# A change to a kernel

A Trainium2 kernel in raw Bass. Each change is traced through the code before it is run; then its result is given, and at the end why.

## The inputs

From the reference program:

~~~python
D_MODEL = 1024
BATCH = 1
SEQ = 1024
DEPTH = 1
DEC_BATCH = 8
DEC_SEQ = 4
PAST_LEN = 4096
PAGE_SIZE = 128
N_META = 16
MIX_WIDTH = D_MODEL
GLA_HEADS = 4
GLA_DV = MIX_WIDTH // 2 // GLA_HEADS
GLA_DK = GLA_DV // 2
GLA_GATE_RANK = 16
GLA_TAU = 16.0
GLA_CHUNK = 64
MLA_HEADS = 8
MLA_DV = MIX_WIDTH // 2 // MLA_HEADS
MLA_NOPE = 64
MLA_ROPE = 32
MLA_Q_LORA = 384
MLA_KV_LORA = 256
MLA_SCALE = (MLA_NOPE + MLA_ROPE) ** -0.5
ROPE_BASE = 10000.0
Q_BLOCK = 128
D_FF = 2816
CONV_W = 3
DN_ALPHA = (2.0 * DEPTH) ** 0.25
DN_BETA = (8.0 * DEPTH) ** -0.25
NORM_EPS = 1e-5
NEG_INF = -1e30
IN_SIZES = (GLA_HEADS * GLA_DK, GLA_HEADS * GLA_DK, GLA_HEADS * GLA_DV, GLA_HEADS * GLA_DV,
            GLA_GATE_RANK, MLA_Q_LORA, MLA_KV_LORA, MLA_ROPE)
IN_OFFSETS = tuple(int(o) for o in np.cumsum(IN_SIZES)[:-1])
IN_COLS = int(sum(IN_SIZES))
V_START = 2 * GLA_HEADS * GLA_DK
V_END = V_START + GLA_HEADS * GLA_DV
kernel_name = 'hymba_gla_mla_deepnorm_step'
~~~

The reference program's inputs, by name, type and shape:

~~~text
x_prompt: float32 [1, 1024, 1024]
x_sample: float32 [8, 4, 1024]
cache_ckv: float32 [320, 128, 256]
cache_krope: float32 [320, 128, 32]
page_table: int32 [8, 32]
state_gla: float32 [8, 4, 64, 128]
state_conv: float32 [8, 2, 2816]
meta_tokens: float32 [16, 1024]
ln_emb_g: float32 [1024]
ln_emb_b: float32 [1024]
w_in: float32 [1024, 2224]
w_gate_up: float32 [16, 256]
b_gate: float32 [256]
gla_norm_g: float32 [128]
mla_q_norm_g: float32 [384]
mla_kv_norm_g: float32 [256]
w_uq: float32 [384, 768]
w_uk: float32 [256, 512]
w_uv: float32 [256, 512]
w_o: float32 [1024, 1024]
ln1_g: float32 [1024]
ln1_b: float32 [1024]
w_ffn_in: float32 [1024, 5632]
conv_w: float32 [3, 2816]
conv_b: float32 [2816]
w_down: float32 [2816, 1024]
ln2_g: float32 [1024]
ln2_b: float32 [1024]
~~~

## The kernel

This version passes the check below. Parts that the changes do not touch are left out, as marked.

~~~python
from contextlib import ExitStack
import numpy as np
import concourse.bass as bass
from concourse import mybir
ALU = mybir.AluOpType
ACT = mybir.ActivationFunctionType
AX = mybir.AxisListType
F32 = mybir.dt.float32
F32R = mybir.dt.float32r
I32 = mybir.dt.int32
P = 128
D = 1024
KC = D // P
SEQ = 1024
N_META = 16
DEC_B, DEC_T = 8, 4
NS = DEC_B * DEC_T
T = NS + N_META + SEQ
ROWS0 = NS + N_META
NT = 1 + SEQ // P
# ... lines 21 to 26 left out
MH, NOPE, ROPE, VD = 8, 64, 32, 64
QD = NOPE + ROPE
QL, KVL = 384, 256
MLA_SCALE = QD ** -0.5
DFF = 2816
# ... lines 32 to 43 left out
C_ID, C_COS, C_SIN, C_CM, C_SN, C_SEG = 0, 128, 272, 416, 544, 608
# ... lines 45 to 47 left out
def shape_constants():
# ... lines 49 to 51 left out
    half = ROPE // 2
# ... lines 53 to 77 left out
    w[:, SEQ:] = np.tile(c[0:32, C_CM:C_CM + 32], (4, 1))
    lane = (np.arange(P) % 8).astype(np.float32).reshape(P, 1)
    return c, g, s, w, lane
def build(nc, ins, outs):
    with ExitStack() as ctx:
        base = 16512
        limit = 229344 - base
        def at(name, shape, off, dt=F32):
            n = int(np.prod(shape[1:])) * 4
            assert off + n <= limit, (name, off, n, limit)
            return nc.alloc_sbuf_tensor_at(name, list(shape), dt, offset=base + off)
        def sem(name):
            return ctx.enter_context(nc.semaphore(name))
        ps = ctx.enter_context(nc.psum_tensor("ps", [P, 8, 512], F32))
# ... lines 92 to 101 left out
        E0 = 14688
# ... lines 103 to 156 left out
        def dve_settle(ins):
            steps["dve"] += 1
            ins.then_inc(dve_step, 1)
            nc.vector.wait_ge(dve_step, steps["dve"])
        def pool_settle(ins):
            steps["pool"] += 1
            ins.then_inc(pool_step, 1)
            nc.gpsimd.wait_ge(pool_step, steps["pool"])
        def act_settle(ins):
            steps["act"] += 1
            ins.then_inc(act_step, 1)
# ... lines 168 to 188 left out
        def load_x(sp, n):
# ... lines 190 to 193 left out
            if i == 0:
                sp.dma_start(xs[n % XS][0:NS, :], ins["x_sample"].rearrange("b t d -> (b t) d")).then_inc(x_loaded[n % XS], 16)
                sp.dma_start(xs[n % XS][NS:ROWS0, :], ins["meta_tokens"]).then_inc(x_loaded[n % XS], 16)
            else:
                sp.dma_start(xs[n % XS][:, :], ins["x_prompt"][0, P * (i - 1):P * i, :]).then_inc(x_loaded[n % XS], 16)
        def x_count(n):
            return 16 * (n // XS + 1) + (16 if AB_TILES[n] == 0 else 0)
        def load_w(sp, s):
# ... lines 202 to 204 left out
            sp.dma_start(w_raw[W_SLOT[s]][:, :, 0:n],
                         ins["w_in"][:, c:c + n].rearrange("(k p) n -> p k n", p=P)).then_inc(w_loaded[W_SLOT[s]], 16)
# ... lines 207 to 215 left out
        def sp_ab(sp):
            load_x(sp, 0)
            for t, name in ((lng, "ln_emb_g"), (lnb, "ln_emb_b")):
                sp.dma_start(t[:, :], ins[name].rearrange("(a d) -> a d", a=1).broadcast_to((P, D))).then_inc(gain_loaded, 16)
# ... lines 220 to 224 left out
            sp.dma_start(consts[:, P:C_N], ins["c_f32"][:, P:C_N]).then_inc(const_loaded, 16)
            sp.dma_start(gmask[:, :], ins["c_mask"]).then_inc(const_loaded, 16)
            sp.dma_start(kvg[:, :], ins["mla_kv_norm_g"].rearrange("(a d) -> a d", a=1).broadcast_to((P, KVL))).then_inc(const_loaded, 16)
# ... lines 228 to 231 left out
            sp.dma_start(lane[:, :], ins["c_lane"]).then_inc(const_loaded, 16)
            sp.dma_start(ptab[:, :], ins["page_table"].rearrange("b (w q) -> (b w) q", q=16)).then_inc(const_loaded, 16)
# ... lines 234 to 241 left out
            sp.dma_start(wgu[:, :], ins["w_gate_up"]).then_inc(gla_loaded, 16)
            sp.dma_start(scanm[:, :], ins["c_scan"]).then_inc(gla_loaded, 16)
# ... lines 244 to 455 left out
        def act_ab(act):
            act.dma_start(ident, ins["c_f32"][:, 0:P]).then_inc(ident_loaded, 16)
# ... lines 458 to 558 left out
        t_x = at("t_x", [P, 2, T], O_DECAY)
        t_b = at("t_b", [P, 2, T], O_DECAY + 8576)
        t_a = at("t_a", [P, 2, T], O_GATE)
        t_e = at("t_e", [P, 2, T], O_GATE + 8576)
        lane = at("lane", [P, 1], O_DECAY)
        ptab = at("ptab", [2 * DEC_B, 16], O_DECAY + 64, I32)
        pagef = at("pagef", [2 * DEC_B, 16, 8], O_DECAY + 128)
        row_at = at("row_at", [P, 2 * DEC_B, 4], 3520, I32)
        rope_at = at("rope_at", [P, 2 * DEC_B], 3776, I32)
        first_row = at("first_row", [P, 2 * DEC_B], 3840)
        scanm = at("scanm", [P, T], O_GATE + 8576)
        aT = at("aT", [RANK, T], O_GATE + 12864)
        wgu = at("wgu", [RANK, 256], 5440)
# ... lines 572 to 578 stand in the diff
        qbz = at("qbz", [P, 2, DEC_B, ROWS0], E0 + 14912)
        ogb = [at(f"ogb{i}", [P, 2, 2, GV], o) for i, o in enumerate((E0 + 17984, E0 + 47168))]
        sq_junk = at("sq_junk", [P, GV], E0 + 49216)
# ... lines 582 to 612 left out
        mult, add, sub = ALU.mult, ALU.add, ALU.subtract
        U_BANKS = ((2, 3, 7), (4, 5, 6))
        RUNS = ((0, NS, DEC_T), (NS, ROWS0, N_META), (ROWS0, T, CH))
# ... lines 616 to 618 left out
        def sp_c(sp):
            sp.wait_ge(group_done, last_group[7] + 1)
            for m in range(2):
                sp.dma_start(s_in[:, m, :, :], ins["state_gla"][:, 2 * m:2 * m + 2, :, :]
# ... lines 623 to 772 left out
        def dve_c(dve):
# ... lines 774 to 795 left out
            def states(i):
                for c in range(2):
# ... lines 798 to 801 left out
                    for m in range(2):
                        last = nc.vector.scalar_tensor_tensor(
                            out=sst[(n + 1) % 4][:, m, :], in0=sst[n % 4][:, m, :], scalar=ebl[:, m, 9 + n:10 + n],
                            in1=ps[:, 2 + c, P * m:P * m + P], op0=mult, op1=add)
# ... lines 806 to 829 left out
            for m in range(2):
                dve.wait_ge(u_done, m + 1)
                for b in range(DEC_B):
                    nc.vector.scalar_tensor_tensor(
                        out=s_in[:, m, b, :], in0=s_in[:, m, b, :], scalar=ebl[:, m, b:b + 1],
                        in1=ps[:, U_BANKS[m][b // 4], GV * (b % 4):GV * (b % 4) + GV], op0=mult, op1=add)
# ... lines 836 to 846 left out
        def pool_c(pool):
            for i in range(NT):
                r = rows(i)
                pool.wait_ge(osum_ready, i + 1)
                pool_settle(nc.gpsimd.tensor_scalar(orow[0:r, i % 2, 4:8], orow[0:r, i % 2, 0:4], 1.0 / GV, EPS, mult, add))
# ... lines 852 to 858 left out
            pool.wait_ge(state_ready, 2 + 16)
            pool.dma_start(outs["gla_prompt"][0].rearrange("(m h) d e -> (h d) m e", m=2),
# ... lines 861 to 870 stand in the diff
        v_tail = at("v_tail", [N_META, 512], E0 + 155584)
        w_uk = at("w_uk_sb", [P, 2, 512], E0 + 25600)
        w_uv_p = at("w_uv_p", [P, 2, 512], E0 + 29696)
        w_ukT = at("w_ukT", [NOPE, MH, 2, P], E0 + 161728)
# ... lines 875 to 881 stand in the diff
        mla_loaded = sem("mla_loaded")
        prep_done = sem("prep_done")
# ... lines 884 to 889 left out
        waiting = [("v", j) for j in range(SEQ // P)] + [("vt", 0)]
        blocks = [("kn", hp, b) for b in range(3) for hp in range(4)]
        reach = {("v", j): tile_of(NS + P * (j + 1)) for j in range(SEQ // P)}
# ... lines 893 to 914 left out
        def out_of_psum(eng, key):
            eng.wait_ge(prep_act, act_at[index[key] + 1])
            if dve_at[index[key] + 1]:
                eng.wait_ge(prep_dve, dve_at[index[key] + 1])
        def sp_d(sp):
            sp.wait_ge(group_done, len(groups))
            sp.dma_start(w_uk[:, :, :], ins["w_uk"].rearrange("(k p) n -> p k n", p=P)).then_inc(mla_loaded, 16)
            sp.wait_ge(u_done, 2)
            sp.dma_start(w_uv_p[:, :, :], ins["w_uv"].rearrange("(k p) n -> p k n", p=P)).then_inc(mla_loaded, 16)
            sp.wait_ge(state_ready, 2)
            sp.wait_ge(state_stored, 32)
            sp.dma_start(w_uq[:, :, :, :], ins["w_uq"].rearrange("(k p) (h d) -> p k h d", p=P, d=QD)).then_inc(mla_loaded, 16)
# ... lines 927 to 1111 left out
        def wait_group_out(eng, g):
            eng.wait_ge(pt_act, group_out_at[g][0])
            if group_out_at[g][1]:
                eng.wait_ge(pt_dve, group_out_at[g][1])
# ... lines 1116 to 1347 left out
        def slot_free(eng, z):
            if z == 0:
                eng.wait_ge(prep_done, index[("ckv", NT - 1)] + 1)
                eng.wait_ge(latent_stored, 96)
            if z == 1:
                eng.wait_ge(score_done, N_ATT)
            if z >= SLOTS:
                eng.wait_ge(spv_done, z - SLOTS + 1 + (z - SLOTS) // 8 + 1)
# ... lines 1356 to 1373 left out
        def sp_e(sp):
            sp.wait_ge(prep_done, index[("qn", 3, 2)] + 1)
            sp.dma_start(wide[:, :], ins["c_wide"]).then_inc(mla_loaded, 16)
# ... lines 1377 to 1379 left out
            sp.dma_start(w_uv[:, :, :], ins["w_uv"].rearrange("(k p) n -> p k n", p=P)).then_inc(mla_loaded, 16)
# ... lines 1381 to 1400 left out
        def wait_turn_out(eng, n):
            z, t = divmod(n, N_TURN)
            if turn_engine(n) == "act":
                eng.wait_ge(past_act, 4 * z + t // 2 + 1)
            else:
                eng.wait_ge(past_dve, 5 * z + t // 2 + 1)
# ... lines 1407 to 1496 left out
        def take_out(eng, copy, t, z, n):
            eng.wait_ge(past_turned, n + 1)
            if z >= 2:
                eng.wait_ge(ss_done, z - 2 + (z - 2) // 8 + 2)
# ... lines 1501 to 1559 left out
        def wo_low_part(dve, n):
            k = W_ORDER[n]
            dve.wait_ge(wo_high, n + 1)
            nc.vector.tensor_tensor(wo_lo[:, k, :], wo_raw[:, k, :], wo_hi(k).bitcast(F32), sub).then_inc(wo_split, 1)
# ... lines 1564 to 1572 left out
        def dve_e(dve):
            dve.wait_ge(o_out, N_JOBS)
            dve.wait_ge(latent_stored, 96)
            def maxes(k):
# ... lines 1577 to 1581 left out
                if s is None:
                    dve_settle(nc.vector.tensor_tensor(x, x, consts[:, C_SN + NS * g:C_SN + NS * g + NS], add))
# ... lines 1584 to 1596 left out
            def accumulate(k):
# ... lines 1598 to 1603 left out
                else:
                    last = nc.vector.scalar_tensor_tensor(out=l, in0=sst_m[:, k - 1, M_L:M_L + 1], scalar=a,
                                                          in1=sst_m[:, k, M_SUM:M_SUM + 1], op0=mult, op1=add)
# ... lines 1607 to 1611 left out
                else:
                    last = nc.vector.scalar_tensor_tensor(out=o, in0=o, scalar=a, in1=ps[:, 7, 0:KVL], op0=mult, op1=add)
# ... lines 1614 to 1620 left out
            for k in range(n + 1):
# ... lines 1622 to 1630 left out
                if k >= 1:
                    accumulate(k - 1)
                if k < n and s_steps[k][1] is not None and z + 1 < SETS:
# ... lines 1634 to 1644 stand in the diff
        wo_read = sem("wo_read")
        cat_high = sem("cat_high")
        cat_split = sem("cat_split")
        mix_done = sem("mix_done")
        h1_ready = sem("h1_ready")
        h1_stored = [sem(f"h1_stored{i}") for i in range(2)]
# ... lines 1651 to 1656 stand in the diff
        HALF = (T - FIRST_UP) // 2
        SUB = ((0, 266), (266, 264))
        N_META_UP = 4
# ... lines 1660 to 1663 left out
        def frows(i):
            return rows(F_TILES[i])
        def up_spans(i):
            if F_TILES[i]:
                return ((fcol(i), 0, P),)
            return ((FIRST_UP, 0, NS), (FIRST_UP + NS, FIRST_UP + NS, ROWS0))
        def sp_f(sp):
# ... lines 1671 to 1673 left out
            for t, name in ((lng, "ln1_g"), (lnb, "ln1_b")):
                sp.dma_start(t[:, :], ins[name].rearrange("(a d) -> a d", a=1).broadcast_to((P, D))).then_inc(gain_loaded, 16)
            for i in range(XS):
                sp.wait_ge(h_stored[i], 16 * (3 if i == 0 else 2))
            for i in range(NT):
                if i == 1:
                    sp.wait_ge(so_turned, 3)
                if i >= 2:
                    sp.wait_ge(h1_stored[i % 2], 16 * (i // 2))
                    sp.wait_ge(h1_turned, 2 * (i - 1))
                r = frows(i)
                sp.dma_start(hr[i % 2][0:r, :], h_res[fcol(i):fcol(i) + r, :]).then_inc(hr_loaded[i % 2], 16)
        def cat_hi(act, i):
            if i == 1:
                act.wait_ge(spv_done, N_S)
            if i >= 2:
                act.wait_ge(mix_done, 2 * (i - 1))
# ... lines 1691 to 1709 stand in the diff
            decode_out(act)
            for i in range(NT - 2):
                cat_hi(act, i + 2)
                h1_hi(i)
# ... lines 1714 to 1719 left out
        def dve_f(dve):
            for j in range(4, KC):
                wo_low_part(dve, j)
            def h1_lo(i):
                for h in range(2):
# ... lines 1725 to 1731 stand in the diff
                r = frows(i)
                x = hr[i % 2][0:r, :]
                dve.wait_ge(mix_done, 2 * (i + 1))
                dve.wait_ge(hr_loaded[i % 2], 16 * (i // 2 + 1))
                b = mix_bank(i)
                dve_settle(nc.vector.scalar_tensor_tensor(out=x, in0=x, scalar=ALPHA,
                                                          in1=ps[0:r, b:b + 2, :].rearrange("p b c -> p (b c)"),
                                                          op0=mult, op1=add))
                norm_stats(i, r, x).then_inc(stats_done, 1)
            def tile_norm(i):
                r = frows(i)
                dve.wait_ge(rstd_done, NT + i + 1)
                norm_apply(i, r, hr[i % 2][0:r, :]).then_inc(h1_ready, 1)
            cat_lo(dve, 1)
            dve.wait_ge(gain_loaded, 64)
            for i in range(NT - 1):
                tile_sum(i)
                if i + 2 < NT:
                    cat_lo(dve, i + 2)
# ... lines 1751 to 1762 stand in the diff
                k = W_ORDER[n]
                c = slice(512 * h, 512 * h + 512)
                return mm3(ps[:, mix_bank(i) + h, :], [x[i % 2][:, k, :] for x in (cs_hi, cs_lo)],
                           [wo_hi(k)[:, c], wo_lo[:, k, c]], n == 0, n == KC - 1)
            def first_mix():
                pe.wait_ge(cat_split, 1)
                for n in range(KC):
                    pe.wait_ge(wo_split, n + 1)
                    for h in range(2):
                        last = mix_part(0, n, h)
                        if n == KC - 1:
                            last.then_inc(mix_done, 1)
            def mix(i):
                pe.wait_ge(cat_split, i + 1)
                if i >= 2:
                    pe.wait_ge(stats_done, NT + i - 1)
                for h in range(2):
                    for n in range(KC):
                        last = mix_part(i, n, h)
                    last.then_inc(mix_done, 1)
                    if i == 1 and h == 0:
                        decode_values(pe)
            def turn(i):
                r = frows(i)
# ... lines 1787 to 1793 stand in the diff
                    last.then_inc(h1_turned, 1)
            def last_mix():
                i = NT - 1
                pe.wait_ge(cat_split, NT)
                for n in range(KC):
                    for h in range(2):
                        last = mix_part(i, n, h)
                        if n == KC - 1:
                            last.then_inc(mix_done, 1)
# ... lines 1803 to 1813 left out
            pe.wait_ge(h1_split, 2 * (NT - 1))
# ... lines 1815 to 1817 left out
        def pool_f(pool):
            for i in range(NT):
                r = frows(i)
                x = hr[i % 2][0:r, :]
# ... lines 1822 to 1824 left out
                pool.dma_start(h1_res[fcol(i):fcol(i) + r, :], x).then_inc(h1_stored[i % 2], 16)
# ... lines 1826 to 1828 left out
        a11, a21 = f_raw[0][:, :, 0, :], f_raw[0][:, :, 1, :]
        a12, a22 = f_raw[1][:, :, 0, :], f_raw[1][:, :, 1, :]
# ... lines 1831 to 1846 stand in the diff
        gap_lo = at("gap_lo", [P, 4, T], E0 + 162240)
        GAP = slice(FIRST_UP + HALF, T)
# ... lines 1849 to 1854 stand in the diff
        old_out = sem("old_out")
# ... lines 1856 to 1863 stand in the diff
        op_high = sem("op_high")
        op_split = sem("op_split")
# ... lines 1866 to 1870 left out
        ext_old = sem("ext_old")
        g_done = sem("g_done")
# ... lines 1873 to 1879 stand in the diff
        S_OF = (0, 2, 2, 3, 0, 4, 0)
        def product_count(c, q):
# ... lines 1882 to 1891 left out
        def quarter(x, j, n):
            c = FIRST_UP + HALF * n
            return x[:, 4 * j:4 * j + 4, c:c + HALF]
# ... lines 1895 to 1901 stand in the diff
        def load_unit(sp, c, h):
            w = ins["w_ffn_in"].rearrange("(k p) (u f) -> p k u f", p=P, u=2)
            for u in range(2):
                sp.dma_start(f_raw[h][:, :, u, :], w[:, 4 * h:4 * h + 4, u, bass.ds(c * P, P)]).then_inc(f_loaded[h], 16)
        def store_gated(sp, c):
# ... lines 1907 to 1917 stand in the diff
            with sp.Fori(1, FC - 1) as c:
                sp.wait_ge(s_done, 4 * c)
# ... lines 1920 to 1924 left out
            sp.wait_ge(h1_turned, 2 * NT)
# ... lines 1926 to 1928 left out
        def up_part(pe, u, b, h):
# ... lines 1930 to 1932 left out
            for k in range(4):
                last = mm3(ps[:, 3 * u + b, 0:n], [x[h][:, k, u, :] for x in (f_hi, f_lo)],
                           [x[:, 4 * h + k, c0:c0 + n] for x in (h1T_hi, h1T_lo)],
                           h == 0 and k == 0, h == 1 and k == 3)
            return last
        def pe_g(pe):
            for j in range(6):
                if j == 0:
                    pe.wait_ge(old_loaded, 16)
                    pe.wait_ge(stats_done, 2 * NT)
                for c in range(4 * j, min(4 * j + 4, FC)):
                    last = nc.tensor.transpose(ps[:, 6 + j // 3, 64 * (j % 3) + 16 * (c % 4):64 * (j % 3) + 16 * (c % 4) + 16],
                                               old_rows[:, P * c:P * c + P], ident[0:16, 0:16])
            last.then_inc(old_turned, 1)
            def product(c, q):
                pe.wait_ge(op_split, split_count(c, q))
                if T_READY[q]:
                    pe.wait_ge(t_split, T_READY[q])
# ... lines 1951 to 1960 left out
                for s, (c0, n) in enumerate(SUB):
                    for k in range(4):
                        (ah, al), (bh, bl) = (op_hi[q][:, k, :], op_lo[q][:, k, :]), b_part(q, h1T_hi, h1T_lo, k, c0, n)
# ... lines 1964 to 1969 left out
            pe.wait_ge(h1_split, 2 * NT)
# ... lines 1971 to 1980 left out
        def high(act, c, h):
            act.wait_ge(f_loaded[h], 32 * c + 32)
            nc.scalar.activation(f_hi[h][:, :, :, :], f_raw[h][:, :, :, :], ACT.Copy).then_inc(op_high, 1)
        def op_high_part(act, c, q):
            if q in (0, 4, 6):
                act.wait_ge(f_loaded[0 if q == 0 else 1], 32 * c + 32)
            else:
                act.wait_ge(s_done, 4 * c - 4 + S_OF[q])
            nc.scalar.activation(op_hi[q][:, :, :], OP_OF[q], ACT.Copy).then_inc(op_high, 1)
# ... lines 1990 to 1999 left out
        def act_g(act):
            act.wait_ge(old_turned, 1)
            flat = oldT[:, :, :, :].rearrange("p c b j -> p (c b j)")
            nc.scalar.activation(flat[:, 0:192], ps[:, 6, 0:192], ACT.Copy)
# ... lines 2004 to 2014 stand in the diff
            act.wait_ge(a_mm, 1)
            nc.scalar.activation(ext[:, 0:EXT].rearrange("p (b j) -> p b j", b=DEC_B)[:, :, 2:],
                                 ps[:, 0, 0:NS].rearrange("p (b t) -> p b t", b=DEC_B), ACT.Copy)
# ... lines 2018 to 2029 stand in the diff
                act.wait_ge(prod_done, product_count(c - 1, 6))
                op_high_part(act, c, 6)
# ... lines 2032 to 2036 left out
                if more:
                    op_high_part(act, c + 1, 0)
                silu(act, c - 1)
                if more:
                    for q in range(1, 4):
                        act.wait_ge(prod_done, product_count(c, q))
                        op_high_part(act, c + 1, q)
# ... lines 2044 to 2048 left out
                nc.scalar.activation(ext[:, 0:EXT].rearrange("p (b j) -> p b j", b=DEC_B)[:, :, 2:],
                                     ps[:, 0, 0:NS].rearrange("p (b t) -> p b t", b=DEC_B), ACT.Copy)
                nc.scalar.activation(ext[:, EXT:EXT + 232], ps[:, 0, 34:266], ACT.Copy)
                nc.scalar.activation(ext[:, EXT + 232:EXT + 496], ps[:, 1, 0:264], ACT.Copy).then_inc(x_out, 1)
                if more:
                    op_high_part(act, c + 1, 4)
                    act.wait_ge(prod_done, product_count(c, 5))
                    op_high_part(act, c + 1, 5)
# ... lines 2057 to 2063 left out
        def low(dve, c, h):
            dve.wait_ge(op_high, 2 * c + (h + 1))
            nc.vector.tensor_tensor(f_lo[h][:, :, :, :], f_raw[h][:, :, :, :], f_hi[h][:, :, :, :].bitcast(F32),
                                    sub).then_inc(op_split, 1)
# ... lines 2068 to 2077 stand in the diff
            else:
                dve.wait_ge(conv_dve, 2 * c + 1)
            nc.vector.scalar_tensor_tensor(out=conv[:, :], in0=ext[:, j:j + LC],
                                           scalar=vcol[:, bass.ds(c + V_ROWS["conv_w"] + j * FC, 1)],
                                           in1=conv[:, :], op0=mult, op1=add).then_inc(conv_dve, 1)
        def gated_up(dve, c):
# ... lines 2084 to 2087 left out
            n = (NS + SEQ) // 2
            nc.vector.tensor_tensor(gst[:, 0, 0:NS].rearrange("p (b t) -> p b t", b=DEC_B),
                                    conv[:, 0:EXT].rearrange("p (b j) -> p b j", b=DEC_B)[:, :, 0:DEC_T],
                                    up[:, 0, 0:NS].rearrange("p (b t) -> p b t", b=DEC_B), mult)
            m = HALF - NS - N_META_UP
# ... lines 2093 to 2139 stand in the diff
                op_low_part(dve, c, 6)
                if more:
                    op_low_part(dve, c + 1, 0)
# ... lines 2143 to 2145 left out
                for s, (c0, n) in enumerate(SUB):
                    last = nc.vector.tensor_tensor(u2[:, c0:c0 + n], ps[:, 2 + s, 0:n], p1[:, c0:c0 + n], add)
                last.then_inc(acc_out, 1)
                if more:
                    sums(dve, c + 1)
                gated_up(dve, c - 1)
                dve.wait_ge(prod_done, product_count(c, 3))
                for s, (c0, n) in enumerate(SUB):
                    last = nc.vector.tensor_tensor(u3[:, c0:c0 + n], ps[:, 2 + s, 0:n], p1[:, c0:c0 + n], add)
                last.then_inc(acc_out, 1)
                dve.wait_ge(acc_out, acc_count(c, U3))
                for s, (c0, n) in enumerate(SUB):
                    last = nc.vector.tensor_tensor(up[:, 1, c0:c0 + n], ps[:, 4 + s, 0:n], u3[:, c0:c0 + n], add)
                last.then_inc(acc_out, 1)
                if more:
                    for q in range(1, 5):
                        op_low_part(dve, c + 1, q)
# ... lines 2163 to 2167 left out
                for s, (c0, n) in enumerate(SUB):
                    e = EXT + 496 + c0
                    last = nc.vector.tensor_tensor(ext[:, e:e + n], ps[:, 4 + s, 0:n], u2[:, c0:c0 + n], add)
                last.then_inc(acc_out, 1)
                if more:
                    op_low_part(dve, c + 1, 5)
# ... lines 2174 to 2176 left out
                for s, (c0, n) in enumerate(SUB):
                    last = nc.vector.tensor_tensor(up[:, 0, c0:c0 + n], ps[:, 2 + s, 0:n], p1[:, c0:c0 + n], add)
                last.then_inc(acc_out, 1)
            with dve.Fori(1, FC - 1) as c:
                body(c, True)
            body(FC - 1, False)
            late_tap(dve, FC - 1, 1)
# ... lines 2184 to 2209 stand in the diff
                pool.wait_ge(x_out, ext_count(c))
                if not (isinstance(c, int) and c == 0):
                    pool.wait_ge(acc_out, acc_count(c, C12))
                nc.gpsimd.tensor_copy(newT[:, bass.ds(c, 1), 0:16].rearrange("p a (b j) -> p (a b) j", b=DEC_B), e[:, :, 4:6])
                nc.gpsimd.tensor_copy(newT[:, bass.ds(c, 1), 16:18].rearrange("p a j -> p (a j)"),
                                      ext[:, EXT + SEQ:EXT + SEQ + 2]).then_inc(new_kept, 1)
# ... lines 2216 to 2228 left out
        d_raw = [at(f"d_raw{i}", [P, D], o) for i, o in enumerate((6400, 10496, E0 + 8192, E0 + 12288))]
        d_hi = [at(f"d_hi{i}", [P, D], o, F32R) for i, o in enumerate((E0, E0 + 113312, E0 + 24576))]
        d_lo = [at(f"d_lo{i}", [P, D], o, F32R) for i, o in enumerate((E0 + 4096, E0 + 117408, E0 + 28672))]
# ... lines 2232 to 2235 left out
        yd = at("yd", [NS, D], E0 + 36864)
        y = [at(f"y{i}", [P, D], E0 + 152512 + 4096 * i) for i in range(6)]
        new_rows = at("new_rows", [18, DFF], E0 + 177088)
        ln2g = at("ln2g", [P, D], E0 + 188352)
        ln2b = at("ln2b", [P, D], E0 + 192448)
# ... lines 2241 to 2260 left out
        def load_d(sp, m):
            g, k = h_steps[m]
            c, n = step_cols(g)
            sp.dma_start(d_raw[m % RAW][:, :], ins["w_down"][P * k:P * k + P, :]).then_inc(d_loaded[m % RAW], 16)
# ... lines 2265 to 2275 left out
        def step_low(dve, m):
# ... lines 2277 to 2280 left out
            nc.vector.tensor_tensor(d_lo[m % SPL][:, :], d_raw[m % RAW][:, :], d_hi[m % SPL][:, :].bitcast(F32),
                                    sub).then_inc(d_split, 1)
        Y_LOAD_AT = {(0, 4): 0, (0, 6): 1, (0, 8): 2, (1, 4): 3, (1, 6): 4, (1, 8): 5, (1, 12): 6, (2, 4): 7, (2, 6): 8}
        def sp_h(sp):
# ... lines 2285 to 2288 left out
            for i in range(2):
                sp.wait_ge(h1_stored[i], 16 * (5 - i))
            for t, name in ((ln2g, "ln2_g"), (ln2b, "ln2_b")):
                sp.dma_start(t[:, :], ins[name].rearrange("(a d) -> a d", a=1).broadcast_to((P, D))).then_inc(gain_loaded, 16)
# ... lines 2293 to 2335 left out
        def dve_h(dve):
# ... lines 2337 to 2364 left out
            def tile_center(j):
# ... lines 2366 to 2370 left out
                nc.vector.scalar_tensor_tensor(out=x, in0=x, scalar=stat[0:r, 16 * j + 12:16 * j + 13],
                                               in1=ln2g[0:r, :], op0=sub, op1=mult).then_inc(dve_step, 1)
            def tile_scale(j):
# ... lines 2374 to 2377 left out
                nc.vector.scalar_tensor_tensor(out=x, in0=x, scalar=stat[0:r, 16 * j + 14:16 * j + 15],
                                               in1=ln2b[0:r, :], op0=mult, op1=add).then_inc(y_ready, 1)
# ... lines 2380 to 2557 left out
def kernel(**inputs):
# ... lines 2559 to 2565 left out
    ins = {n[3:]: nc.dram_tensor(n, a.shape, _mybir.dt.from_np(a.dtype), kind="ExternalInput").ap()
# ... lines 2567 to 2571 left out
~~~

## The check

Each version is built for the chip and then run in the instruction-level simulator with its race detector on. The run must end, and the outputs must be finite and agree with the reference within bounds. A version can fail by a data race, a semaphore race, a deadlock, NaN or inf, wrong values, a read of memory that it has not written, or a refusal by the build. The simulator fills memory that was never written with NaN and refuses most reads of bytes that still belong to an earlier tile. The race detector takes semaphore waits and drains, with what follows from them, as order. Queue order serves between TensorE's matmuls and transposes, except in the row-tile case below; on another engine it does not order a compute instruction's write after an earlier compute instruction's read, whatever the distance. It also counts as data races, when nothing orders them, two engines on one PSUM bank and 32-partition quadrant, reads included; two matmuls from different row tiles of one tiling mode into one bank and quadrant; and two Pool instructions in which different Q7 cores both read or both write the same 16 partitions, the cores being counted from each operand's start partition. A wait on an engine's compute instruction covers its earlier compute instructions. Most reads of SBUF or PSUM bytes last written under another tensor's name are refused, padding included.

## Change 1, to the kernel above

~~~diff
--- before.py
+++ after.py
@@ -572,7 +572,7 @@
         qb, kd = t_x, t_b
         s_in = at("s_in", [P, 2, DEC_B, GV], E0 + 93184)
         vz = [at(f"vz{i}", [ROWS0, 9, 2, GV], o) for i, o in enumerate((E0 + 30016, E0 + 55360))]
-        catT = at("catT", [P, KC, T], E0 + 68608)
+        catT = at("catT", [P, KC, T], E0 + 68640)
         att = [at(f"att{i}", [P, 2, 2, P], E0 + 4288 + 2048 * i) for i in range(2)]
         osb = [at(f"osb{i}", [P, 2, 2, GV], E0 + 8384 + 2048 * i) for i in range(2)]
         kdt = [at(f"kdt{i}", [P, 2, P], E0 + 12864 + 1024 * i) for i in range(2)]
@@ -861,10 +861,10 @@
                            sst[16 % 4][:, :, :]).then_inc(last_state_stored, 16)
         qT = at("qT", [P, MH, T], E0)
         kT = at("kT", [P, MH, T], E0 + 34304)
-        w_uq = at("w_uq_sb", [P, 3, MH, QD], E0 + 68608 + 17152)
-        w_uqn = at("w_uqn", [P, 3, MH, NOPE], E0 + 102912)
-        w_uqr = at("w_uqr", [P, 3, MH, ROPE], E0 + 102912 + 6144)
-        w_uv = at("w_uv_sb", [P, 2, 512], E0 + 119296)
+        w_uq = at("w_uq_sb", [P, 3, MH, QD], E0 + 68640 + 17152)
+        w_uqn = at("w_uqn", [P, 3, MH, NOPE], E0 + 102944)
+        w_uqr = at("w_uqr", [P, 3, MH, ROPE], E0 + 102944 + 6144)
+        w_uv = at("w_uv_sb", [P, 2, 512], E0 + 119328)
         cqT = at("cqT", [P, 3, T], E0 + 117760)
         ckvT = at("ckvT", [P, 2, T], E0 + 130624)
         v_h = at("v_h", [P, SEQ // P, 512], E0 + 139200)
@@ -875,7 +875,7 @@
         probs = [at(f"probs{i}", [P, N_META + SEQ], E0 + 117760 + 4160 * i) for i in range(2)]
         ptb = [at(f"ptb{i}", [P, SEQ // P, P], E0 + 157632 + 4096 * i) for i in range(3)]
         pt_tail = [at(f"pt_tail{i}", [N_META, P], E0 + 116224 + 512 * i) for i in range(2)]
-        wide = at("wide", [P, SEQ + 32], E0 + 102912)
+        wide = at("wide", [P, SEQ + 32], E0 + 102944)
         rinv = at("rinv", [P, 2], 8960)
         rs = [at(f"rs{i}", [P, P], 9536 + 512 * i) for i in range(2)]
         rb = [at(f"rb{i}", [P, P], 10560 + 512 * i) for i in range(2)]
@@ -1634,11 +1634,12 @@
                     pack_rotary(z + 1)
                 if k < n:
                     maxes(k)
-        cs_hi = [at(f"cs_hi{i}", [P, KC, P], E0 + 102912 + 8192 * i, F32R) for i in range(2)]
-        cs_lo = [at(f"cs_lo{i}", [P, KC, P], E0 + 107008 + 8192 * i, F32R) for i in range(2)]
-        hr = [at(f"hr{i}", [P, D], E0 + o) for i, o in enumerate((123392, 119296))]
+        cs_hi = [at(f"cs_hi{i}", [P, KC, P], E0 + 102944 + 8192 * i, F32R) for i in range(2)]
+        cs_lo = [at(f"cs_lo{i}", [P, KC, P], E0 + 107040 + 8192 * i, F32R) for i in range(2)]
+        hr = [at(f"hr{i}", [P, D], E0 + o) for i, o in enumerate((123424, 119328))]
         h1T_hi = at("h1T_hi", [P, KC, T], E0 + 127936, F32R)
         h1T_lo = at("h1T_lo", [P, KC, T], E0 + 162240, F32R)
+        h1T = at("h1T", [P, KC, T], E0 + 68640)
         h1_res = nc.dram_tensor("h1_res", (T, D), F32, kind="Internal").ap()
         hr_loaded = [sem(f"hr_loaded{i}") for i in range(2)]
         wo_split = sem("wo_split")
@@ -1651,6 +1652,7 @@
         h1_turned = sem("h1_turned")
         h1_high = sem("h1_high")
         h1_split = sem("h1_split")
+        t_summed = sem("t_summed")
         F_TILES = list(range(1, NT)) + [0]
         FIRST_UP = N_META - 4
         UP = ((FIRST_UP, 354), (FIRST_UP + 354, 354), (FIRST_UP + 708, 352))
@@ -1691,19 +1693,23 @@
             if i == NT - 1:
                 act.wait_ge(so_out, 3)
             c = fcol(i)
-            nc.scalar.activation(cs_hi[i % 2][:, :, :], catT[:, :, c:c + P], ACT.Copy).then_inc(cat_high, 1)
+            r = frows(i)
+            nc.scalar.activation(cs_hi[i % 2][:, :, 0:r], catT[:, :, c:c + r], ACT.Copy).then_inc(cat_high, 1)
         def cat_lo(dve, i):
             c = fcol(i)
             dve.wait_ge(cat_high, i + 1)
-            nc.vector.tensor_tensor(cs_lo[i % 2][:, :, :], catT[:, :, c:c + P], cs_hi[i % 2][:, :, :].bitcast(F32),
+            r = frows(i)
+            nc.vector.tensor_tensor(cs_lo[i % 2][:, :, 0:r], catT[:, :, c:c + r], cs_hi[i % 2][:, :, 0:r].bitcast(F32),
                                     sub).then_inc(cat_split, 1)
         def act_f(act):
             def h1_hi(i):
                 for h in range(2):
                     act.wait_ge(h1_turned, 2 * i + h + 1)
-                    for c, a, b in up_spans(i):
-                        last = nc.scalar.activation(h1T_hi[:, 4 * h:4 * h + 4, c:c + b - a],
-                                                    ps[:, 4 + h, :].rearrange("p (k t) -> p k t", k=4)[:, :, a:b], ACT.Copy)
+                    act.wait_ge(cat_split, i + 1)
+                    for x in (h1T_hi, h1T):
+                        for c, a, b in up_spans(i):
+                            last = nc.scalar.activation(x[:, 4 * h:4 * h + 4, c:c + b - a],
+                                                        ps[:, 4 + h, :].rearrange("p (k t) -> p k t", k=4)[:, :, a:b], ACT.Copy)
                     last.then_inc(h1_high, 1)
             cat_hi(act, 1)
             latents_out(act)
@@ -1725,7 +1731,7 @@
                     dve.wait_ge(h1_high, 2 * i + h + 1)
                     for c, a, b in up_spans(i):
                         last = nc.vector.tensor_tensor(h1T_lo[:, 4 * h:4 * h + 4, c:c + b - a],
-                                                       ps[:, 4 + h, :].rearrange("p (k t) -> p k t", k=4)[:, :, a:b],
+                                                       h1T[:, 4 * h:4 * h + 4, c:c + b - a],
                                                        h1T_hi[:, 4 * h:4 * h + 4, c:c + b - a].bitcast(F32), sub)
                     last.then_inc(h1_split, 1)
             def tile_sum(i):
@@ -1751,12 +1757,13 @@
                 tile_norm(i)
                 if i >= 1:
                     h1_lo(i - 1)
+                if i >= 5:
+                    t_sums(dve, i - 5)
             low(dve, 0, 0)
             low(dve, 0, 1)
             tile_sum(NT - 1)
             h1_lo(NT - 2)
             tile_norm(NT - 1)
-            raw_block(dve, nc.vector, 0, 1)
             h1_lo(NT - 1)
         def pe_f(pe):
             def mix_part(i, n, h):
@@ -1787,7 +1794,7 @@
                 pe.wait_ge(h1_ready, i + 1)
                 for h in range(2):
                     if i >= 1:
-                        pe.wait_ge(h1_split, 2 * (i - 1) + h + 1)
+                        pe.wait_ge(h1_high, 2 * (i - 1) + h + 1)
                     for k in range(4):
                         last = nc.tensor.transpose(ps[:, 4 + h, P * k:P * k + r],
                                                    hr[i % 2][0:r, P * (4 * h + k):P * (4 * h + k) + P], ident[0:r, 0:r])
@@ -1831,16 +1838,14 @@
         s_sum = [at(f"s_sum{i}", [P, 4, P], E0 + 113312 + 2048 * i)[:, :, :] for i in range(4)]
         op_hi = [at(f"op_hi{q}", [P, 4, P], E0 + 8192 + 4096 * q, F32R) for q in range(7)]
         op_lo = [at(f"op_lo{q}", [P, 4, P], E0 + 10240 + 4096 * q, F32R) for q in range(7)]
-        t_hi = [at(f"t_hi{j}", [P, 4, HALF], E0 + 36864 + 8480 * j, F32R) for j in range(4)]
-        t_lo = [at(f"t_lo{j}", [P, 4, HALF], E0 + 70784 + 8480 * j, F32R) for j in range(4)]
-        t_sum = [at(f"t_sum{j}", [P, 4, HALF], E0 + 70784 + 8480 * j) for j in range(4)]
-        b_raw = {(0, 0): at("b_raw00", [P, 4, HALF], E0 + 36864), (0, 1): at("b_raw01", [P, 4, HALF], E0 + 36864 + 16960),
-                 (1, 1): t_sum[2], (1, 0): t_sum[3]}
+        t_hi = [at(f"t_hi{j}", [P, 4 if j < 3 else 3, HALF], E0 + 36864 + 8480 * j, F32R) for j in range(4)]
+        t_lo = at("t_lo", [P, KC, T], E0 + 68640, F32R)
+        T_SLOT = ((0, 0), (1, 1), (0, 1), (1, 0))
         EXT = DEC_B * (DEC_T + 2)
         ext = at("ext", [P, EXT + 2 + SEQ], E0 + 104704)
         LC = EXT + SEQ
         conv = at("conv", [P, LC], E0 + 109024)
-        old_rows = at("old_rows", [2 * DEC_B, DFF], E0 + 70784)
+        old_rows = at("old_rows", [2 * DEC_B, DFF], E0 + 104704)
         oldT = at("oldT", [P, FC, DEC_B, 2], 2496)
         newT = at("newT", [P, FC, 18], E0 + 196544)
         gap_hi = at("gap_hi", [P, 4, T], E0 + 127936)
@@ -1849,6 +1854,7 @@
         u2, u3, p1 = gap_hi[:, 0, GAP], gap_hi[:, 1, GAP], gap_hi[:, 2, GAP]
         gst = gap_lo[:, 0:2, FIRST_UP + HALF:FIRST_UP + HALF + (NS + SEQ) // 2]
         up = gap_lo[:, 2:4, GAP]
+        t_hi3 = at("t_hi3", [P, KC, T], E0 + 127936, F32R)[:, 3, GAP]
         g_res = nc.dram_tensor("g_res", (FC, P, NS + SEQ), F32, kind="Internal").ap()
         old_loaded = sem("old_loaded")
         old_turned = sem("old_turned")
@@ -1856,8 +1862,6 @@
         f_loaded = [sem(f"f_loaded{i}") for i in range(2)]
         f_used = sem("f_used")
         a_mm = sem("a_mm")
-        t_dve = sem("t_dve")
-        t_pool = sem("t_pool")
         t_high = sem("t_high")
         t_split = sem("t_split")
         s_done = sem("s_done")
@@ -1873,7 +1877,7 @@
         g_stored = sem("g_stored")
         new_kept = sem("new_kept")
         B_OF = ((0, 0), 1, 0, 2, (1, 0), (1, 1), 3)
-        T_READY = (None, 2, 2, 4, None, None, 4)
+        T_READY = (None, 1, 2, 3, None, None, 4)
         ACC = (0, 2, 4, 2, 0, 4, 2)
         FIRST_IN = (True, True, True, False, False, False, False)
         OP_OF = (a11, s_sum[1], s_sum[0], s_sum[2], a12, s_sum[3], a22)
@@ -1895,7 +1899,10 @@
         def b_part(q, x_hi, x_lo, k, c, n):
             o = B_OF[q]
             if isinstance(o, int):
-                return [x[o][:, k, c:c + n] for x in (t_hi, t_lo)]
+                j, half = T_SLOT[o]
+                hi = t_hi3[:, c:c + n] if (o, k) == (3, 3) else t_hi[o][:, k, c:c + n]
+                c += FIRST_UP + HALF * half
+                return [hi, t_lo[:, 4 * j + k, c:c + n]]
             j, half = o
             c += FIRST_UP + HALF * half
             return [x[:, 4 * j + k, c:c + n] for x in (x_hi, x_lo)]
@@ -1907,11 +1914,11 @@
             sp.wait_ge(g_done, c + 1)
             sp.dma_start(g_res[bass.ds(c, 1), :, :].rearrange("a p (b t) -> p (a b) t", b=2), gst).then_inc(g_stored, 16)
         def sp_g(sp):
-            sp.wait_ge(cat_split, NT)
-            sp.dma_start(old_rows[:, :], ins["state_conv"].rearrange("b j f -> (b j) f")).then_inc(old_loaded, 16)
             sp.wait_ge(wo_read, 1)
             load_unit(sp, 0, 0)
             load_unit(sp, 0, 1)
+            sp.wait_ge(mix_done, 2 * NT)
+            sp.dma_start(old_rows[:, :], ins["state_conv"].rearrange("b j f -> (b j) f")).then_inc(old_loaded, 16)
             for h in range(2):
                 sp.wait_ge(op_split, h + 1)
                 load_unit(sp, 1, h)
@@ -2004,11 +2011,15 @@
             nc.scalar.activation(flat[:, 192:352], ps[:, 7, 0:160], ACT.Copy).then_inc(old_out, 1)
             act.wait_ge(mix_done, 2 * NT)
             def t_high_part(j):
-                nc.scalar.activation(t_hi[j][:, :, :], t_sum[j][:, :, :], ACT.Copy).then_inc(t_high, 1)
-            act.wait_ge(t_dve, 3)
+                x = quarter(h1T, *T_SLOT[j])
+                n = 4 if j < 3 else 3
+                last = nc.scalar.activation(t_hi[j][:, :, :], x[:, 0:n, :], ACT.Copy)
+                if j == 3:
+                    last = nc.scalar.activation(t_hi3, x[:, 3, :], ACT.Copy)
+                last.then_inc(t_high, 1)
+            act.wait_ge(t_summed, 20)
+            t_high_part(1)
             t_high_part(0)
-            act.wait_ge(t_dve, 4)
-            t_high_part(1)
             act.wait_ge(f_used, 1)
             op_high_part(act, 1, 0)
             op_high_part(act, 1, 1)
@@ -2018,12 +2029,12 @@
             nc.scalar.activation(ext[:, EXT:EXT + 320], ps[:, 0, 34:354], ACT.Copy)
             nc.scalar.activation(ext[:, EXT + 320:EXT + 674], ps[:, 1, 0:354], ACT.Copy)
             nc.scalar.activation(ext[:, EXT + 674:EXT + 1026], ps[:, 2, 0:352], ACT.Copy).then_inc(x_out, 1)
-            act.wait_ge(t_pool, 3)
-            t_high_part(3)
-            act.wait_ge(t_pool, 4)
             t_high_part(2)
             act.wait_ge(prod_done, 1)
-            for q in range(2, 6):
+            op_high_part(act, 1, 2)
+            op_high_part(act, 1, 3)
+            t_high_part(3)
+            for q in range(4, 6):
                 op_high_part(act, 1, q)
             tap(act, 0)
             def body(c, more):
@@ -2068,10 +2079,15 @@
         def op_low_part(dve, c, q):
             dve.wait_ge(op_high, split_count(c, q))
             nc.vector.tensor_tensor(op_lo[q][:, :, :], OP_OF[q], op_hi[q][:, :, :].bitcast(F32), sub).then_inc(op_split, 1)
-        def raw_block(eng, ops, j, n):
-            eng.wait_ge(h1_split, 2 * (NT - n))
-            ops.tensor_tensor(b_raw[j, n][:, :, :], quarter(h1T_hi, j, n).bitcast(F32), quarter(h1T_lo, j, n).bitcast(F32),
-                              add).then_inc(t_pool if j else t_dve, 1)
+        T_RANGES = ((48, 158), (158, 286), (286, 414), (414, 542), (FIRST_UP, 48))
+        def t_sums(dve, n):
+            a, b = T_RANGES[n]
+            b11, b12, b21, b22 = [h1T[:, 4 * j:4 * j + 4, a + HALF * h:b + HALF * h] for j in range(2) for h in range(2)]
+            dve.wait_ge(h1_split, 2 * (n + 5))
+            for i, (out, x, y) in enumerate(((b11, b12, b11), (b12, b22, b12), (b22, b22, b11), (b21, b21, b22))):
+                if i >= 2:
+                    dve.wait_ge(t_summed, 4 * n + (1 if i == 2 else 3))
+                nc.vector.tensor_tensor(out, x, y, sub).then_inc(t_summed, 1)
         def late_tap(dve, c, j):
             if j:
                 dve.wait_ge(conv_act, 2 * c + 1)
@@ -2093,47 +2109,50 @@
             nc.vector.tensor_tensor(gst[:, 0, NS:NS + m], conv[:, EXT:EXT + m], up[:, 0, NS + N_META_UP:HALF], mult)
             nc.vector.tensor_tensor(gst[:, 0, NS + m:n], conv[:, EXT + m:EXT + n - NS], up[:, 1, 0:n - NS - m], mult)
             nc.vector.tensor_tensor(gst[:, 1, :], conv[:, EXT + n - NS:LC], up[:, 1, n - NS - m:HALF], mult).then_inc(g_done, 1)
-        def s_part(ops, i):
+        def s_part(i):
             out, x, y, op = ((s_sum[0], a21, a22, add), (s_sum[1], s_sum[0], a11, sub),
                              (s_sum[2], a11, a21, sub), (s_sum[3], a12, s_sum[1], sub))[i]
-            ops.tensor_tensor(out, x, y, op).then_inc(s_done, 1)
+            nc.vector.tensor_tensor(out, x, y, op).then_inc(s_done, 1)
         def sums(dve, c):
             for h in range(2):
                 dve.wait_ge(f_loaded[h], 32 * c + 32)
-            s_part(nc.vector, 0)
+            s_part(0)
             dve.wait_ge(s_done, 4 * c - 3)
-            s_part(nc.vector, 1)
-            s_part(nc.vector, 2)
+            s_part(1)
+            s_part(2)
             dve.wait_ge(s_done, 4 * c - 2)
-            s_part(nc.vector, 3)
+            s_part(3)
         def dve_g(dve):
             dve.wait_ge(h1_turned, 2 * NT)
             def t_low_part(j, n):
                 dve.wait_ge(t_high, n)
-                nc.vector.tensor_tensor(t_lo[j][:, :, :], t_sum[j][:, :, :], t_hi[j][:, :, :].bitcast(F32),
-                                        sub).then_inc(t_split, 1)
-            raw_block(dve, nc.vector, 0, 0)
+                lo, x = quarter(t_lo, *T_SLOT[j]), quarter(h1T, *T_SLOT[j])
+                if j < 3:
+                    last = nc.vector.tensor_tensor(lo, x, t_hi[j][:, :, :].bitcast(F32), sub)
+                else:
+                    nc.vector.tensor_tensor(lo[:, 0:3, :], x[:, 0:3, :], t_hi[3][:, :, :].bitcast(F32), sub)
+                    last = nc.vector.tensor_tensor(lo[:, 3, :], x[:, 3, :], t_hi3.bitcast(F32), sub)
+                last.then_inc(t_split, 1)
+            t_sums(dve, 3)
+            t_sums(dve, 4)
             dve.wait_ge(old_turned, 1)
-            dve.wait_ge(t_dve, 2)
-            nc.vector.tensor_tensor(t_sum[0][:, :, :], b_raw[0, 1][:, :, :], b_raw[0, 0][:, :, :], sub).then_inc(t_dve, 1)
-            dve.wait_ge(t_dve, 3)
-            dve.wait_ge(t_pool, 1)
-            nc.vector.tensor_tensor(t_sum[1][:, :, :], b_raw[1, 1][:, :, :], t_sum[0][:, :, :], sub).then_inc(t_dve, 1)
-            dve.wait_ge(t_dve, 4)
-            t_low_part(0, 1)
+            for i in range(2):
+                dve.wait_ge(h1_stored[i], 16 * (5 - i))
+            sums(dve, 1)
+            t_low_part(1, 1)
+            t_low_part(0, 2)
             op_low_part(dve, 1, 0)
             op_low_part(dve, 1, 1)
-            dve.wait_ge(t_pool, 3)
-            t_low_part(1, 2)
+            t_low_part(2, 3)
             dve.wait_ge(prod_done, 1)
             nc.vector.tensor_copy(up[:, 0, 0:354], ps[:, 3, 0:354]).then_inc(acc_out, 1)
             nc.vector.tensor_copy(up[:, 0, 354:HALF], ps[:, 4, 0:HALF - 354])
             nc.vector.tensor_copy(up[:, 1, 0:708 - HALF], ps[:, 4, HALF - 354:354])
             nc.vector.tensor_copy(up[:, 1, 708 - HALF:HALF], ps[:, 5, 0:352]).then_inc(acc_out, 1)
-            t_low_part(3, 3)
             op_low_part(dve, 1, 2)
-            t_low_part(2, 4)
-            for q in range(3, 6):
+            op_low_part(dve, 1, 3)
+            t_low_part(3, 4)
+            for q in range(4, 6):
                 op_low_part(dve, 1, q)
             def body(c, more):
                 late_tap(dve, c - 1, 1)
@@ -2184,26 +2203,6 @@
             late_tap(dve, FC - 1, 0)
         def pool_g(pool):
             e = ext[:, 0:EXT].rearrange("p (b j) -> p b j", b=DEC_B)
-            raw_block(pool, nc.gpsimd, 1, 1)
-            pool.wait_ge(mix_done, 2 * NT)
-            raw_block(pool, nc.gpsimd, 1, 0)
-            for i in range(2):
-                pool.wait_ge(h1_stored[i], 16 * (5 - i))
-            pool.wait_ge(h1_turned, 2 * NT)
-            for h in range(2):
-                pool.wait_ge(f_loaded[h], 64)
-            s_part(nc.gpsimd, 0)
-            pool.wait_ge(s_done, 1)
-            s_part(nc.gpsimd, 1)
-            pool.wait_ge(t_dve, 4)
-            pool.wait_ge(t_pool, 2)
-            nc.gpsimd.tensor_tensor(t_sum[3][:, :, :], b_raw[1, 0][:, :, :], t_sum[1][:, :, :], sub).then_inc(t_pool, 1)
-            pool.wait_ge(t_dve, 2)
-            pool.wait_ge(t_pool, 1)
-            nc.gpsimd.tensor_tensor(t_sum[2][:, :, :], b_raw[1, 1][:, :, :], b_raw[0, 1][:, :, :], sub).then_inc(t_pool, 1)
-            s_part(nc.gpsimd, 2)
-            pool.wait_ge(s_done, 2)
-            s_part(nc.gpsimd, 3)
             pool.wait_ge(old_out, 1)
             nc.gpsimd.tensor_copy(e[:, :, 0:2], oldT[:, 0, :, :]).then_inc(ext_old, 1)
             def keep(c):
~~~

### Trace

1. Hunks in order.
 - `catT` moves from `E0 + 68608` to `E0 + 68640`. `w_uq`, `w_uqn`, `w_uqr`, `w_uv`, `wide`, `cs_hi`, `cs_lo` and `hr` move by 32 bytes too.
 - `h1T` [P, 8, 1072] is new on `catT`'s bytes. The semaphore `t_summed` is new.
 - `cat_hi` and `cat_lo` are cut to `r` columns.
 - `h1_hi` waits on `cat_split` and copies PSUM banks 4 and 5 twice, to `h1T_hi` and `h1T`.
 - `h1_lo` reads `h1T` in place of PSUM. `t_sums` is called from `dve_f` for n = 0, 1, 2, and `raw_block` goes.
 - `turn` waits on `h1_high` in place of `h1_split`.
 - `t_hi` shrinks in slot 3, `t_lo` becomes one tensor on `h1T`'s bytes, and `old_rows` moves to `E0 + 104704`.
 - `t_hi3` is new in `h1T_hi`'s k = 3 gap. `t_dve` and `t_pool` go, and `T_READY` becomes (None, 1, 2, 3, None, None, 4).
 - `b_part` reads the new places, and `sp_g` loads `old_rows` after `mix_done`.
 - `act_g` reorders its high parts. `t_sums`, the `s_part` calls and `t_low_part` run on VectorE, and the Pool block goes.

2. Space. T = 32 + 16 + 1024 = 1072, so one [P, 8, T] tensor takes 8 * 1072 * 4 = 34304 bytes, and `catT` ends at E0 + 102944. That is where `w_uqn`, `wide` and `cs_hi[0]` now start. `w_uv` runs 119328 to 123424, where `hr[0]` starts; `hr[0]` ends at 127520, below 127936. No overlap arises at these boundaries.

3. Does `t_hi[3]` run into `h1T`? HALF = (1072 - 12) // 2 = 530. Its start is 36864 + 3 * 8480 = 62304 and its size is 3 * 530 * 4 = 6360, so it ends at 68664, 24 bytes past 68640. Those bytes are columns 0 to 5 of k = 0. `h1T` and `t_lo` are used from `FIRST_UP` = 12 on, and `catT` is dead by then. The overlap is harmless, and the 32-byte shift makes it so.

4. Is `h1T` written over `catT` that is still to be read? For tile i, `h1_hi` waits `act.wait_ge(cat_split, i + 1)`, and `cat_lo(i)` waits for `cat_high`, so both readers of that tile's columns have finished. Tile columns are `fcol(i)` onwards, `r` wide, and the cut to `r` keeps the last tile (48 columns) from reading columns 48 to 127, which by then hold `h1T`. `mix` still uses all of `cs_hi` in the last tile; its columns 48 on hold an older tile under the same name, and `tile_sum` uses only `ps[0:r]`. This closes.

5. PSUM banks 4 and 5: only ScalarE reads them now. `pe.wait_ge(h1_high, 2 * (i - 1) + h + 1)` follows the second copy, since `last.then_inc(h1_high, 1)` sits after the loop over both outputs. A wait on that instruction covers the earlier ones, so `turn` is ordered.

6. The values of `t_sums`. The four lines give b11 = b12 - b11, b12 = b22 - b12, b22 = b22 - new b11, b21 = b21 - new b22. With `T_SLOT` = ((0,0), (1,1), (0,1), (1,0)) these are the old T0, T2, T1 and T3. The ranges 48-158, 158-286, 286-414, 414-542 and 12-48 tile 12 to 542, and their images at +530 end at 1072. The arithmetic is right.

7. Does tile data exist in time? n = 0 needs columns up to 688. The wait is `h1_split >= 10`, which covers tiles 0 to 4, whose columns end at 48 + 640 = 688. n = 3 needs 1072, and 16 covers tiles 0 to 7, also 1072. n = 4 waits for 18, all nine. The same wait orders `h1_lo`'s reads of `h1T` before these in-place writes.

8. What orders the four instructions within one `t_sums` call? Take n = 0.
 - i = 0 has out b11 and inputs b12, b11: it reads `h1T[:, 0:4, 578:688]`.
 - i = 1 has out b12 and inputs b22, b12: it writes `h1T[:, 0:4, 578:688]`.
 - The guard is `if i >= 2:`, so no wait stands between i = 0 and i = 1.
 Both run on VectorE, and the write of i = 1 covers exactly the bytes that i = 0 reads. The check says that queue order on an engine other than TensorE does not order a write after an earlier read, whatever the distance. The Trainium skill, on the Vector engine, describes a pipeline drain after each operation but says it is not a fence for data and that same-engine dependences need a semaphore.

9. Does a later wait cover the pair? The wait `t_summed >= 4 * n + 1` comes before i = 2, after i = 1 has been issued, and can be met by i = 0 alone. So i = 0 against i = 1 stays unordered.

10. A second pair follows. i = 1 reads b22 and i = 2 writes b22. At i = 2 the count waited for is 1, which i = 0 supplies; ordering i = 1 would need 2. For n = 0 these are columns 578 to 688 of k = 4 to 7. i = 3 waits for 3, which covers i = 2 and everything earlier. A middle trip, n = 2 (counts 9 and 11), and the last, n = 4 (17 and 19), repeat the same two gaps.

11. In-place operands within one instruction (b11 in i = 0, b21 in i = 3) have the same pattern for input and output, so they raise nothing.

12. The rest, briefly. `sp_g` loads `old_rows` (104704 to 115968) after `mix_done` 2 * NT, when `cs_hi` and `cs_lo` are dead; `s_sum[0]` and `s_sum[1]` overlap it, and `dve.wait_ge(old_turned, 1)` precedes `sums(dve, 1)`. `t_high_part` waits `t_summed >= 20`, which is 4 * 5, so the count can be met. `t_low_part` writes `t_lo` where it reads `h1T`, element on element, after `t_high` in the order 1, 0, 2, 3, the order of ScalarE's calls. `T_READY` then gives q = 1 (T1) one, q = 2 (T0) two, q = 3 (T2) three and q = 6 (T3) four, which agrees.

13. Names. `b_part` reads `t_lo` bytes last written as `t_lo`, and `t_hi3` covers the slot that `t_hi[3]` leaves out, written under that name by `t_high_part(3)`. No dependency cycle shows: `t_sums` waits on VectorE's own earlier increments, and ScalarE's `cat_split` wait is for a `cat_lo` issued before.

14. Weighing. Counts, values, space and names close. The two write-after-read pairs in `t_sums` do not, and they are there on every schedule from the first call, in `dve_f` at i = 5. The race detector should report i = 1's write of b12 against i = 0's read of it. The forecast is a data race.

Verdict before the run: it fails with a data race (chance of passing: 10 in 100).

### Result

The version passed the check. It also gave the right result on a Trainium2 chip.

## Why change 1 passed

A near version failed with a data race:

~~~text
PsumBankConflict: PSUM bank conflict (core 0): DVE READ(ps) and the earlier Activation READ(ps) both use PSUM bank 4, partitions 0-31, and nothing orders them: the earlier instruction is Activation instruction #637 and engine DVE is only synchronized with Activation instructions through #635.
Prior Instruction I-2177 : ACT Activation wait:S[cat_split]>=7 out=[dt.float32@h1T_182_set+816:[[8576, 128], [1072, 4], [1, 128]]] in=[dt.float32@ps_set+2048:[[4096, 128], [1, 512]], 0, 1, 0] func=ActivationFunctionType.Copy  update:S[h1_raw]++1
[cut]
~~~

From that version to this one (the hunks that bear on the fault; 4 others are left out):

~~~diff
--- before.py
+++ after.py
@@ -1707,14 +1706,10 @@
                 for h in range(2):
                     act.wait_ge(h1_turned, 2 * i + h + 1)
-                    for c, a, b in up_spans(i):
-                        last = nc.scalar.activation(h1T_hi[:, 4 * h:4 * h + 4, c:c + b - a],
-                                                    ps[:, 4 + h, :].rearrange("p (k t) -> p k t", k=4)[:, :, a:b], ACT.Copy)
+                    act.wait_ge(cat_split, i + 1)
+                    for x in (h1T_hi, h1T):
+                        for c, a, b in up_spans(i):
+                            last = nc.scalar.activation(x[:, 4 * h:4 * h + 4, c:c + b - a],
+                                                        ps[:, 4 + h, :].rearrange("p (k t) -> p k t", k=4)[:, :, a:b], ACT.Copy)
                     last.then_inc(h1_high, 1)
-                act.wait_ge(cat_split, i + 1)
-                for h in range(2):
-                    for c, a, b in up_spans(i):
-                        last = nc.scalar.activation(h1T[:, 4 * h:4 * h + 4, c:c + b - a],
-                                                    ps[:, 4 + h, :].rearrange("p (k t) -> p k t", k=4)[:, :, a:b], ACT.Copy)
-                    last.then_inc(h1_raw, 1)
             cat_hi(act, 1)
             latents_out(act)
@@ -1737,5 +1732,5 @@
                     for c, a, b in up_spans(i):
                         last = nc.vector.tensor_tensor(h1T_lo[:, 4 * h:4 * h + 4, c:c + b - a],
-                                                       ps[:, 4 + h, :].rearrange("p (k t) -> p k t", k=4)[:, :, a:b],
+                                                       h1T[:, 4 * h:4 * h + 4, c:c + b - a],
                                                        h1T_hi[:, 4 * h:4 * h + 4, c:c + b - a].bitcast(F32), sub)
                     last.then_inc(h1_split, 1)
@@ -1800,6 +1795,5 @@
                 for h in range(2):
                     if i >= 1:
-                        pe.wait_ge(h1_split, 2 * (i - 1) + h + 1)
-                        pe.wait_ge(h1_raw, 2 * (i - 1) + h + 1)
+                        pe.wait_ge(h1_high, 2 * (i - 1) + h + 1)
                     for k in range(4):
                         last = nc.tensor.transpose(ps[:, 4 + h, P * k:P * k + r],
@@ -2090,5 +2084,5 @@
             a, b = T_RANGES[n]
             b11, b12, b21, b22 = [h1T[:, 4 * j:4 * j + 4, a + HALF * h:b + HALF * h] for j in range(2) for h in range(2)]
-            dve.wait_ge(h1_raw, 2 * (n + 5))
+            dve.wait_ge(h1_split, 2 * (n + 5))
             for i, (out, x, y) in enumerate(((b11, b12, b11), (b12, b22, b12), (b22, b22, b11), (b21, b21, b22))):
                 if i >= 2:
~~~

The easiest break was PSUM banks 4 and 5. `h1_hi` now reads each bank twice, once for `h1T_hi` and once for `h1T`, while `h1_lo` used to read the same bank from VectorE. Here `h1_lo` takes `h1T[:, 4 * h:4 * h + 4, c:c + b - a]`, so only ScalarE reads these banks after the transposes. `last.then_inc(h1_high, 1)` follows the loop over both outputs, so one wait orders both copies for `h1_lo` and for `turn`.

The near version still read `ps[:, 4 + h, :]` in `h1_lo` behind `h1_high`, while the `h1T` copies came later and incremented `h1_raw`, which `h1_lo` did not await. The message shows that: #637 writes `h1T` from bank 4 and updates `h1_raw`, and DVE is synchronized only through #635, likely the `h1T_hi` copy of that half. Its `cat_split>=7` means tile 6. The deciding rule, two engines on one bank and quadrant with reads included, comes from the PSUM page and the message.

`catT` bytes stay safe through `act.wait_ge(cat_split, i + 1)` and the cut to `r`. `t_sums` sees complete tiles through `h1_split`.

The trace in hindsight. Steps 8 to 10 turned `if i >= 2:` into a race. The run reported none, so the check's sentence on writes after earlier reads was applied too widely.

Step 11 named only i = 0 and i = 3 as in place, but `(b12, b22, b12)` and `(b22, b22, b11)` are too. Each disputed writer itself reads the very bytes it writes, after the earlier reader on the same queue. Likely that is why the detector accepts the pair; no message confirms it. The printed tuples show the feature, but not that the detector honours it.

Step 8 also stretched the Vector page: its stale results are reads after writes. Those in `t_sums` (new b11 for i = 2, new b22 for i = 3) do have waits, `4 * n + 1` and `4 * n + 3`. What fell in step 14 is the forecast of a report, not that the pairs are there on every schedule. Step 5 did close the near version's fault correctly.

To carry over. When a second copy out of a PSUM bank is added, check that every other engine's access to that bank and 32-partition quadrant is ordered against each copy (here by a wait on the last one) or moves to SBUF. Before calling a VectorE write after a read a race, note whether the writer reads those same bytes in place.
